# A change to a kernel

A Trainium2 kernel in raw Bass. Each change is traced through the code before it is run; then its result is given, and at the end why.

## The inputs

From the reference program:

~~~python
D_MODEL = 1024
BATCH = 1
SEQ = 512
DEPTH = 1
ROPE_THETA = 500000.0
EPS = 1e-6
Q_BLOCK = 128
NEG = -1e30
MLA_HEADS = 8
MLA_NOPE = 64
MLA_ROPE = 32
MLA_QK = MLA_NOPE + MLA_ROPE
MLA_V = 64
MLA_Q_LORA = 768
MLA_KV_LORA = 256
NSA_HEADS = 8
NSA_KV_GROUPS = 2
NSA_REP = NSA_HEADS // NSA_KV_GROUPS
NSA_HEAD = 64
NSA_ROT = NSA_HEAD // 4
CMP_LEN = 32
CMP_STRIDE = 16
CMP_HIDDEN = 256
SEL_LEN = 64
SEL_TOP = 8
SEL_Q_BLOCK = 64
WINDOW = 256
N_NSA_BRANCH = 3
FORCE_BONUS = 1e4
KV_W = NSA_KV_GROUPS * NSA_HEAD
N_BRANCH = 2
D_FF = -(-8 * D_MODEL // (3 * 256)) * 256
N_MOD = 6
IN_SIZES = (MLA_Q_LORA, MLA_KV_LORA, MLA_ROPE, NSA_HEADS * NSA_HEAD,
            KV_W, KV_W, KV_W, KV_W, KV_W, KV_W,
            NSA_HEADS * N_NSA_BRANCH, D_MODEL, D_MODEL)
D_IN = sum(IN_SIZES)
DEPTH_2 = 2
HEAD_DIM = 64
N_HEADS = D_MODEL // HEAD_DIM
N_HEADS_A = N_HEADS // 4
N_HEADS_B = N_HEADS // 4
N_HEADS_C = N_HEADS - N_HEADS_A - N_HEADS_B
WIDTH_A = N_HEADS_A * HEAD_DIM
def setup_inputs(seed=0):
    out = dict(first_inputs(seed))
    for name, value in second_inputs(seed + 1).items():
        if name != "x":
            out[name + "_2"] = value
    return out
def setup_inputs(seed=0):
    import zlib
    import numpy as np
    out = dict(_drawn_inputs(seed))
    spreads = {}
    factors = {'norm1_gain': 8.0,
     'mla_q_a_gain': 8.0,
     'mla_kv_a_gain': 8.0,
     'mla_q_gain': 8.0,
     'mla_k_gain': 8.0,
     'nsa_q_gain': 8.0,
     'nsa_kc_gain': 8.0,
     'nsa_ks_gain': 8.0,
     'nsa_kw_gain': 8.0,
     'cmp_pos_k': 8.0,
     'cmp_w1_k': 3.048,
     'cmp_w2_k': 3.172,
     'cmp_pos_v': 4.097,
     'norm2_gain': 7.092,
     'g_mix_2': 2.992,
     'lambda_k1_2': 4.108,
     'lambda_q2_2': 2.84,
     'g_diff_2': 42.848,
     'g_ffn_2': 7.945,
     'conv_b_2': 15.498,
     'g_final_2': 22.924}
    for name, (base, spread) in spreads.items():
        noise = np.random.default_rng([zlib.crc32(name.encode()), seed]).standard_normal(out[name].shape)
        drawn = base * np.exp(spread * noise) if base else spread * noise
        out[name] = __import__('jax').numpy.asarray(drawn.astype(out[name].dtype))
    for name, factor in factors.items():
        out[name] = (out[name] * factor).astype(out[name].dtype)
    return out
~~~

## The kernel

This version passes the check below. Parts that the changes do not touch are left out, as marked.

~~~python
import math
from contextlib import ExitStack
import numpy as np
import concourse.bass as bass
from concourse import mybir
D_MODEL, SEQ = 1024, 512
P = 128
KD = D_MODEL // P
TT = SEQ // P
LAYERS = 2
MLA_HEADS, MLA_NOPE, MLA_ROPE, MLA_V = 8, 64, 32, 64
MLA_QK = MLA_NOPE + MLA_ROPE
Q_LORA, KV_LORA = 768, 256
HEADS, GROUPS, HD = 8, 2, 64
REP = HEADS // GROUPS
# ... lines 16 to 32 left out
N_IN, N_TAIL, N_QB, N_KVB, N_GATE, N_OM, N_ON, N_WOUT = 8, 2, 3, 1, 8, 2, 2, 4
N_UP, N_DOWN, N_IN2 = D_FF // 128, FB // 2, 12
PER_LAYER = N_IN2 + N_WOUT + N_UP + N_DOWN
N_SLABS = (N_IN + N_TAIL + N_QB + N_KVB + N_GATE + N_OM + N_ON + N_WOUT + N_UP + N_DOWN
# ... lines 37 to 61 left out
def build(nc, xT_d, slabs_d, ada_d, c_d, cols_d, rows_d, consts_d, strips_d, pos_d, cpos_d,
# ... lines 63 to 65 left out
    ds = bass.ds
    ctx = ExitStack()
    with ctx:
        def sb(name, shape, dt=f32):
            return ctx.enter_context(nc.sbuf_tensor(name, shape, dt))
        def sem(name):
            return ctx.enter_context(nc.semaphore(name))
        xT = sb("xT", [P, KD, SEQ])
# ... lines 74 to 76 left out
        aux = sb("aux", [P, 2, D_MODEL])
# ... lines 78 to 93 left out
        def at(name, offset, shape, dt=f32):
            n = 4 * int(np.prod(shape[1:]))
            assert offset + n <= arena_size, (name, offset + n)
            return nc.alloc_sbuf_tensor_at(name, shape, dt, offset=arena_at + offset)
# ... lines 98 to 142 left out
        k_rope = at("k_rope", 89472, [P, 4, TT * MLA_ROPE // 2])
        qT_far = at("qT_far", 101248, [P, 2, SEQ])
# ... lines 145 to 150 stand in the diff
        OmT_lo = at("OmT_lo", 40960, [P, 4, SEQ], f32r)
        g_hi = at("g_hi", 70528, [P, KD, SEQ], f32r)
        g_lo = at("g_lo", 86912, [P, KD, SEQ], f32r)
        OnT_hi = at("OnT_hi", 70528, [P, 4, SEQ], f32r)
        OnT_lo = at("OnT_lo", 78720, [P, 4, SEQ], f32r)
# ... lines 156 to 169 stand in the diff
        T2a = at("T2a", 57344, [P, 8, SEQ])
        T2b = aux[:].rearrange("p a (b s) -> p (a b) s", s=SEQ)
        ring_2 = at("ring_2", 81920, [P, 9, SEQ])
        rope_2 = at("rope_2", 81920, [P, 4, 512])
        O2 = at("O2", 100352, [P, TT, D_MODEL])
# ... lines 175 to 180 left out
        PS = ctx.enter_context(nc.psum_tensor("PS", [P, 8, 512], f32))
# ... lines 182 to 190 left out
        ident, mean_w = const("ident"), const("mean")
        causal = const("causal")
# ... lines 193 to 202 left out
        hi_done, slab_split, slab_used = sem("hi_done"), sem("slab_split"), sem("slab_used")
        zero_ready = sem("zero_ready")
        ada_loaded = [sem("ada_loaded0"), sem("ada_loaded1")]
        ada_used = sem("ada_used")
        arrived = {"pe": sem("pe_arrived"), "act": sem("act_arrived"), "dve": sem("dve_arrived")}
        x_ready, sq_ready, mean_ready, root_ready = sem("x_ready"), sem("sq_ready"), sem("mean_ready"), sem("root_ready")
        pair_ready = sem("pair_ready")
        part_ready, part_hi, part_low = sem("part_ready"), sem("part_hi"), sem("part_low")
# ... lines 211 to 217 stand in the diff
        conv_started, conv_ready = sem("conv_started"), sem("conv_ready")
        heads_sq, heads_sum, heads_root = sem("heads_sq"), sem("heads_sum"), sem("heads_root")
# ... lines 220 to 231 left out
        c_valued, c_taken_act, c_taken_dve = sem("c_valued"), sem("c_taken_act"), sem("c_taken_dve")
# ... lines 233 to 237 left out
        mla_q_ready, mla_k_ready = sem("mla_q_ready"), sem("mla_k_ready")
        mla_turned, mla_act, mla_dve = sem("mla_turned"), sem("mla_act"), sem("mla_dve")
        attended = sem("attended")
# ... lines 241 to 248 left out
        def _(sp):
            def load_first_ada(q):
                sp.dma_start(ada_first[:, 4 * q:4 * q + 4, :], ada_d[4 * q:4 * q + 4].rearrange("c p f -> p c f")
                             ).then_inc(ada_first_loaded[q], 16)
# ... lines 253 to 261 stand in the diff
            sp.dma_start(crow[:], c_d.partition_broadcast(P)).then_inc(crow_loaded, 16)
            load_slab(0, 2)
            load_first_ada(0)
            sp.dma_start(xT[:], xT_d).then_inc(x_loaded, 16)
            load_first_ada(1)
            for dst, src in ((cols[:], cols_d), (consts[:], consts_d)):
                sp.dma_start(dst, src).then_inc(const_loaded, 16)
# ... lines 269 to 271 left out
            for dst, src in ((rows[:], rows_d.partition_broadcast(P)), (strip2[:], strips_d[0]),
# ... lines 273 to 277 left out
                sp.dma_start(dst, src).then_inc(rest_loaded, 16)
            def two_slabs(i):
# ... lines 280 to 306 stand in the diff
            first = KD * (4 + LAYERS)
            for k in range(0, KD, 2):
                sp.wait_ge(part_ready, first + k + 2)
                sp.dma_start(out_d[:, k:k + 2, :], t3[:, k:k + 2, :]).then_inc(stored, 16)
            sp.wait_ge(stored, 16 * KD // 2)
        @block.gpsimd
        def _(pool):
# ... lines 314 to 316 left out
            def split(slot, n, nth, first=False, piece=SLAB, size=SLAB):
                pool.wait_ge(slab_loaded[slot], 16 * nth + 16)
                if not first:
                    pool.wait_ge(slab_used, n - 1)
# ... lines 321 to 349 left out
            def mla_heads():
# ... lines 351 to 354 left out
                for t in (0, 2):
                    part = q_pe[:, t:t + 2]
# ... lines 357 to 360 left out
                pool.drain().then_inc(mla_q_ready, 1)
# ... lines 362 to 393 left out
        class Place:
            def __init__(self):
                self.meets = self.slab = self.drain = self.norms = self.bank = 0
# ... lines 397 to 423 left out
        def key_range(job, j):
            lo = max(0, j - 2) if job["window"] else 0
# ... lines 426 to 441 left out
        mla_jobs = [job(mla_q[h], mla_k[h], lambda kb, h=h: kv_x[:, kb, h, MLA_QK:],
                        O_mla[:, :, 64 * h:64 * h + 64], causal, turned_by=h + 1) for h in range(MLA_HEADS)]
        mla_turns = []
        for h in range(MLA_HEADS):
# ... lines 446 to 451 stand in the diff
            two_jobs.append(job(T2[:, h, :], T2[:, 8 + h // 2, :],
# ... lines 453 to 493 left out
        def turn_split(src, hi, lo, n, gains=None):
# ... lines 495 to 503 left out
        def _(pe):
            at_ = Place()
            meet = meeting("pe", pe, at_)
            def three(out, a_hi_, a_lo_, b_hi_, b_lo_, start, stop):
# ... lines 508 to 514 stand in the diff
                        pe.wait_ge(pair_ready, at_.pairs + 1)
                        at_.pairs += 1
                    else:
                        pe.wait_ge(sq_ready, KD * at_.norms + k + 1)
                    last = nc.tensor.matmul(PS[:, 0, :], mean_w, t[:, k, :], start=not residual and k == 0,
# ... lines 520 to 525 stand in the diff
                        pe.wait_ge(pair_ready, at_.pairs + 1)
                        at_.pairs += 1
                        nc.tensor.matmul(PS[:, 0, :], mean_w, t[:, 1, :], start=True, stop=False)
                return after
            def part_waits(n=KD):
                base = at_.part
                at_.part += n
                return lambda k: pe.wait_ge(part_low, base + k + 1)
            def slab_tokens(slot, hi, lo, k0, nk, n, banks, halves, start, stop, ready=None,
# ... lines 535 to 537 left out
                for k in range(nk):
# ... lines 539 to 548 left out
                    if k == nk - 1:
                        last.then_inc(slab_used, 1)
                    if between:
                        between(k)
            def chunk(bank0, ready=None, banks_ready=None, between=None, n=512):
                for s in (0, 1):
                    pe.wait_ge(slab_split, at_.slab + 1)
                    slab_tokens(at_.slab % 2, h_hi, h_lo, 4 * s, 4, n, bank0, 1, s == 0, s == 1, ready,
                                banks_ready if s == 0 else None,
                                (lambda k: between(4 * s + k)) if between else None)
                    at_.slab += 1
            def squares_mean(t, bank):
                pe.wait_ge(x_ready, at_.x + bank + 1)
                for k in (1, 3, 5, 6, 7):
                    if k < 6:
                        pe.wait_ge(pair_ready, at_.pairs + 1)
                        at_.pairs += 1
                    else:
                        pe.wait_ge(sq_ready, KD * at_.norms + k + 1)
                    last = nc.tensor.matmul(PS[:, bank, :], mean_w, t[:, k, :], start=k == 1, stop=k == 7)
                last.then_inc(mean_ready, 1)
                at_.norms += 1
            def input_tokens(hi, lo, n_chunks, t):
                low0 = KD * (at_.mixes)
# ... lines 573 to 579 stand in the diff
                        if not first:
                            pe.wait_ge(banks_drained, 2 * i + (at_.drain + par - 1))
                        elif par:
                            pe.wait_ge(tok_sum, at_.mixes + 1)
                        for s in (0, 1):
                            pe.wait_ge(slab_split, 4 * i + (at_.slab + 2 * par + s + 1))
# ... lines 586 to 592 stand in the diff
                at_.slab += 2 * n_chunks
# ... lines 594 to 600 stand in the diff
                for k, b in steps:
                    if ready and b == 0:
                        ready(k)
                    if bank_ready and k == 0:
                        bank_ready(b)
                    bs = slice(128 * b, 128 * b + 128)
                    last = three(PS[:, bank_of(b), :], wh[:, k, bs], wl[:, k, bs], hi_k(k), lo_k(k),
# ... lines 608 to 627 stand in the diff
                        kk = k0 + k
                        return (t[:, kk, :] if isinstance(kk, int)
# ... lines 630 to 636 stand in the diff
                one(par, base, 0, True, False)
                with pe.Fori(0, N_DOWN // 2 - 1) as i:
                    for s in (1, 2):
                        one((par + s) % 2, 2 * i + (base + s), 4 * i + 2 * s, False, False)
                for s in (N_DOWN - 2, N_DOWN - 1):
                    if s == N_DOWN - 1:
# ... lines 643 to 652 stand in the diff
                    if q >= 2:
                        pe.wait_ge(turned_dve, at_.turn_d - (2 if q == 2 else 0))
                    feature_slab_fill((par + q) % 2, q, at_.slab + q, g_hi, g_lo, ready if q == 0 else None)
# ... lines 656 to 660 left out
            def ffn_up():
                base, par, drained = at_.slab, at_.slab % 2, at_.ffn
                ready = part_waits()
# ... lines 664 to 672 stand in the diff
                    pair(i, 0, True)
                    pair(i, 1, True)
                pair(FB // 4, 0, True)
                at_.slab += N_UP
                at_.ffn += FB
            def turn(items, split=False, bank0=0, ready=None):
                counts = None if split else turned_counts(items)
                for n, it in enumerate(items):
                    src, w = it[0], (P if split else it[1])
# ... lines 682 to 686 left out
                    elif n >= 8:
                        _, _, acts, dves = items[n - 8]
# ... lines 689 to 701 left out
            def attend(jobs, ring, s_banks=S_BANKS, banks_ready=None, also=None):
                tiles = map_tiles(jobs)
                g0, m0 = at_.tile, at_.map
# ... lines 705 to 714 left out
                for step in range(n + VALUE_LAG):
                    if step < n:
                        m, j = tiles[step]
                        lo, nb = key_range(jobs[m], j)
# ... lines 719 to 731 left out
                    if 0 <= u < n:
                        m, j = tiles[u]
                        lo, nb = key_range(jobs[m], j)
# ... lines 735 to 742 left out
                    if 0 <= u < n:
                        m, j = tiles[u]
                        lo, nb = key_range(jobs[m], j)
# ... lines 746 to 790 left out
            def nsa_turn(n, bank):
                src = nsa_sources(n)
# ... lines 793 to 872 left out
            chunk(0, banks_ready=lambda tt: pe.wait_ge(cmp_dve if tt % 2 else cmp_act, tt // 2 + 1),
                  between=during_latents)
# ... lines 875 to 887 left out
            for s in range(N_QB):
                pe.wait_ge(slab_split, at_.slab + 1)
                slab_tokens(at_.slab % 2, c_hi, c_lo, 2 * s, 2, Q_LORA, 4, 2, s == 0, s == N_QB - 1,
                            ready=lambda k: pe.wait_ge(turned_dve, base + k + 1),
# ... lines 892 to 895 left out
            for tt in range(TT):
# ... lines 897 to 908 left out
                last.then_inc(kv_done if tt < TT - 1 else slab_used, 1)
# ... lines 910 to 917 left out
            def mla_turn(step):
                if step in mla_step:
                    n = mla_step[step]
                    if n < 2:
                        pe.wait_ge(mla_k_ready if n else mla_q_ready, 1)
                    if n > 0:
                        pe.wait_ge(mla_dve if n % 2 == 0 else mla_act, (n + 1) // 2)
                    src = mla_turns[n][0]
# ... lines 926 to 929 left out
            pe.drain().then_inc(attended, 1)
# ... lines 931 to 942 left out
            project(OmT_hi, OmT_lo, N_OM, lambda k: None, om_bank_ready)
# ... lines 944 to 950 stand in the diff
                at_.x += KD
# ... lines 952 to 954 left out
            for layer in range(LAYERS):
# ... lines 956 to 965 left out
                turn(o2_splits, split=True,
                     ready=lambda n: pe.wait_ge(diff_ready, layer + 1) if n == 6 else None)
                base = at_.turn_d - 8
# ... lines 969 to 975 stand in the diff
            at_ = Place()
            meet = meeting("act", act, at_)
            A = nc.scalar.activation
            def norm(t, hi, shift=None, residual=True):
                A(small[:, 8:9], eps_c, ACT.Sqrt)
# ... lines 981 to 987 stand in the diff
                act.wait_ge(mean_ready, at_.norms)
                at_.roots += 1
                A(t[:, KD, :], PS[:, 0, :], ACT.Sqrt, bias=eps_c).then_inc(root_ready, 1)
                if hi is not None:
                    high_parts(t, hi, shift)
            def high_parts(t, hi, shift=None):
                for k in range(KD):
                    act.wait_ge(part_ready, at_.part + k + 1)
                    if shift is None:
                        A(hi[:, k, :], t[:, k, :], ACT.Copy).then_inc(part_hi, 1)
                    else:
                        A(hi[:, k, :], t[:, k, :], ACT.Identity, bias=shift[:, k:k + 1]).then_inc(part_hi, 1)
                at_.part += KD
            def gained(t, hi, gain):
                A(small[:, 8:9], eps_c, ACT.Sqrt)
                for k in range(KD):
                    act.wait_ge(x_ready, at_.x + k + 1)
                    A(t[:, k, :], xT[:, k, :], ACT.Square).then_inc(sq_ready, 1)
                    A(hi[:, k, :], xT[:, k, :], ACT.Copy, scale=gain[:, k:k + 1]).then_inc(gain_hi, 1)
                at_.x += KD
                at_.norms += 1
                at_.mixes += 1
                act.wait_ge(tok_sum, at_.mixes)
                A(tok, tok, ACT.Sqrt, bias=eps_c).then_inc(tok_root, 1)
            def evacuate(dst, n_chunks):
                act.wait_ge(tok_inv, at_.mixes)
                with act.Fori(0, n_chunks // 2) as i:
                    for par in (0, 1):
                        act.wait_ge(slab_used, 4 * i + (at_.slab + 2 * par + 2))
# ... lines 1017 to 1020 left out
            def turn(items):
                for n, (_, w, acts, _) in enumerate(items):
                    if acts:
                        act.wait_ge(turned, at_.turn + n + 1)
                    for dst, scale in acts:
                        A(dst, PS[0:w, n % 8, :], ACT.Copy, scale=scale).then_inc(turned_act, 1)
                at_.turn += len(items)
            def turn_split_high(items, bank0=0):
                for n, (_, hi, lo, gain) in enumerate(items):
                    act.wait_ge(turned, at_.turn + n + 1)
                    A(hi, PS[:, (bank0 + n) % 8, :], ACT.Copy, scale=1.0 if gain is None else gain).then_inc(turned_act, 1)
# ... lines 1032 to 1034 left out
            def attend(jobs, ring, also=None):
# ... lines 1036 to 1038 left out
                for step in range(n + TURN_LAG):
                    if step < n:
                        m, j = tiles[step]
                        _, nb = key_range(jobs[m], j)
# ... lines 1043 to 1052 left out
                    if u >= 0 and tiles[u][1] != TT - 1:
                        _, nb = key_range(jobs[tiles[u][0]], tiles[u][1])
# ... lines 1055 to 1057 left out
                        A(turned_slot(ring, u, slice(0, 128 * nb)), PS[:, S_BANKS + u % PT_BANKS, 0:128 * nb],
                          ACT.Copy).then_inc(copied_act, 1)
# ... lines 1060 to 1065 left out
            act.wait_ge(part_ready, 1)
# ... lines 1067 to 1143 left out
            for r in (0, 1):
                act.wait_ge(c_valued, r + 1)
                A(*take_compressed(r), ACT.Copy).then_inc(c_taken_act, 1)
            act.wait_ge(slab_used, N_IN + N_TAIL)
            A(z_tail[:], PS[:, 0:4, 0:TAIL], ACT.Copy).then_inc(banks_drained, 1)
            act.drain()
            A(kw_sq[:], z_tail[:, :, 0:128], ACT.Square).then_inc(heads_sq, 1)
# ... lines 1151 to 1155 left out
            act.wait_ge(slab_used, at_.slab)
# ... lines 1157 to 1163 left out
            def take_kv(tt):
                if tt < TT - 1:
                    act.wait_ge(kv_done, tt + 1)
                else:
                    act.wait_ge(slab_used, at_.slab + N_KVB)
                src = PS[:, (4 + 2 * tt) % 8:(4 + 2 * tt) % 8 + 2, :].rearrange("p b f -> p (b f)").rearrange(
                    "p (h d) -> p h d", d=MLA_NOPE + MLA_V)
                A(kv_x[:, tt, :, 0:MLA_NOPE], src[:, :, 0:MLA_NOPE], ACT.Copy)
                A(kv_x[:, tt, :, MLA_QK:], src[:, :, MLA_NOPE:], ACT.Copy).then_inc(kv_taken, 1)
# ... lines 1173 to 1180 left out
            def mla_also(step):
                if step in (1, 2):
# ... lines 1183 to 1186 left out
                    A(m_sq[half][:, 0:2 * MLA_HEADS * MLA_NOPE].rearrange("p (t h d) -> p t h d", t=2, d=MLA_NOPE),
                      kv_x[:, 2 * half:2 * half + 2, :, 0:MLA_NOPE], ACT.Square).then_inc(mla_sq, 1)
# ... lines 1189 to 1192 left out
                if step - 1 in mla_step and mla_step[step - 1] % 2 == 0:
                    n = mla_step[step - 1]
                    act.wait_ge(mla_turned, n + 1)
                    A(mla_turns[n][1], PS[0:MLA_QK, 3, :], ACT.Copy, scale=q_gain[0:MLA_QK, :]).then_inc(mla_act, 1)
# ... lines 1197 to 1200 left out
            high_parts(t2, g_hi, mod[:, 0:KD])
            turn_split_high(om_splits, bank0=4)
            for q in range(N_GATE):
                act.wait_ge(slab_used, at_.slab + q + 1)
# ... lines 1205 to 1223 stand in the diff
                            last = A(t, PS[:, bank, :], ACT.Identity, scale=cols[:, ds(f + w, 1)],
# ... lines 1225 to 1233 stand in the diff
                            one(i, half, b)
                for b in (0, 1):
                    one(FB // 4, 0, b)
                at_.slab += N_UP + N_DOWN
                at_.ffn += FB
# ... lines 1239 to 1242 left out
            for layer in range(LAYERS):
# ... lines 1244 to 1251 left out
                A(sq_2[:], O2[:, :, 768:1024], ACT.Square).then_inc(diff_sq, 1)
# ... lines 1253 to 1261 left out
        def _(dve):
# ... lines 1263 to 1267 left out
            def low_part(k, t, hi, lo, shift=None):
                dve.wait_ge(part_hi, at_.part + k + 1)
                if shift is None:
                    V.tensor_tensor(lo[:, k, :], t[:, k, :], hi[:, k, :].bitcast(f32), ALU.subtract
                                    ).then_inc(part_low, 1)
                else:
                    V.scalar_tensor_tensor(out=lo[:, k, :], in0=t[:, k, :], scalar=shift[:, k:k + 1],
                                           in1=hi[:, k, :].bitcast(f32), op0=ALU.add, op1=ALU.subtract
                                           ).then_inc(part_low, 1)
            def norm(t, hi, lo, scale, shift=None, kept=None):
                at_.norms += 1
                at_.roots += 1
                dve.wait_ge(root_ready, at_.roots)
                inv = t[:, KD, :] if kept is None else kept[:]
                then(V.reciprocal(inv, t[:, KD, :]))
                scaled(t, hi, lo, inv, scale, shift)
            def scaled(t, hi, lo, inv, scale, shift=None):
                for k in range(KD + 1):
                    if k < KD:
                        V.scalar_tensor_tensor(out=t[:, k, :], in0=xT[:, k, :], scalar=scale[:, k:k + 1],
                                               in1=inv, op0=ALU.mult, op1=ALU.mult
                                               ).then_inc(part_ready, 1)
# ... lines 1290 to 1292 left out
            def banks(use):
                for b in range(8):
                    if b < 7:
                        dve.wait_ge(bank_done, at_.bank + b + 1)
                    else:
                        dve.wait_ge(slab_used, at_.slab)
                    use(b)
                at_.bank += 7
            def residual(n, t, factor=None, gained=None):
# ... lines 1302 to 1308 left out
                def use(k):
                    if factor is None:
                        i_ = V.tensor_tensor(xT[:, k, :], xT[:, k, :], PS[:, k, :], ALU.add)
                    else:
                        i_ = V.scalar_tensor_tensor(out=xT[:, k, :], in0=PS[:, k, :], scalar=factor[:, k:k + 1],
                                                    in1=xT[:, k, :], op0=ALU.mult, op1=ALU.add)
                    i_.then_inc(x_ready, 1)
# ... lines 1316 to 1322 stand in the diff
                banks(use)
                if gained is not None:
# ... lines 1325 to 1375 left out
            def scale_heads(x, inv, gain, d0=0):
# ... lines 1377 to 1379 left out
                part = x[:, :, :, d0:]
                then(V.tensor_tensor(part, part, gain[0:shape[0], d0:].unsqueeze(1).unsqueeze(1)
                                     .to_broadcast(list(part.shape)), ALU.mult))
            def attend(jobs, ring, s_banks=S_BANKS, also=None):
                tiles = map_tiles(jobs)
                g0, m0 = at_.tile, at_.map
                n = len(tiles)
                for step in range(n + TAKE_LAG):
                    if step < n:
                        m, j = tiles[step]
                        _, nb = key_range(jobs[m], j)
# ... lines 1391 to 1401 left out
                    if 0 <= u < n and tiles[u][1] == TT - 1:
                        _, nb = key_range(jobs[tiles[u][0]], tiles[u][1])
# ... lines 1404 to 1415 left out
            def finish(jb, m):
# ... lines 1417 to 1427 left out
                else:
                    for tt in range(TT):
                        V.scalar_tensor_tensor(out=jb["out"][:, tt, :], in0=o[:, tt, :], scalar=inv[:, tt:tt + 1],
                                               in1=jb["out"][:, tt, :], op0=ALU.mult, op1=ALU.add)
                    dve.drain().then_inc(out_used, 1)
            V.memset(small[:, 0:32], EPS)
            meet()
# ... lines 1435 to 1440 stand in the diff
                        dve.wait_ge(ada_loaded[s], 16 * i + 16)
                        modulate(aux[:, s, :], 2 * i + (2 * KD + s))
                        dve.drain().then_inc(ada_used, 1)
# ... lines 1444 to 1557 left out
            V.tensor_tensor(stats[:, 128:132], stats[:, 128:132], stats[:, 132:136], ALU.add).then_inc(latents_sum, 1)
# ... lines 1559 to 1564 left out
            for r in (2, 3):
                dve.wait_ge(c_valued, r + 1)
# ... lines 1567 to 1586 left out
            dve.wait_ge(slab_used, N_IN + N_TAIL + N_QB)
# ... lines 1588 to 1590 left out
            take_turned(REP + 1, 3)
            for half_ in (0, 1):
                dve.wait_ge(mla_sq, half_ + 1)
                V.tensor_reduce(out=stats[:, 144 + 16 * half_:160 + 16 * half_],
# ... lines 1595 to 1600 stand in the diff
                        V.tensor_reduce(out=stats[:, 176 + 16 * half_:192 + 16 * half_],
                                        in_=m_sq[half_][:, 0:2 * MLA_HEADS * MLA_NOPE].rearrange(
                                            "p (a d) -> p a d", d=MLA_NOPE), op=ALU.add, axis=AX.X)
# ... lines 1604 to 1614 left out
                    V.tensor_copy(mla_turns[n][1], PS[0:MLA_QK, 3, :]).then_inc(mla_dve, 1)
            attend(nsa_jobs + mla_jobs, ring_n, s_banks=3, also=mla_also)
# ... lines 1617 to 1623 stand in the diff
            turn_split_low(on_splits)
# ... lines 1625 to 1641 stand in the diff
                if layer is None:
                    norm(t3, f_hi, f_lo, sc2, sh2)
                else:
                    norm(t3, f_hi, f_lo, col("ffn", layer * KD, KD))
                f0 = at_.ffn
# ... lines 1647 to 1659 stand in the diff
                            for t, bank, fb in ((tg, 4 * half + b, 0), (tv, 4 * half + 2 + b, FB)):
                                w = COLS["conv_w"][0] + (layer * 3 + tap) * 2 * FB + fb
                                sh = 2 - tap
                                V.scalar_tensor_tensor(out=t[:, sh:], in0=PS[:, bank, 0:SEQ - sh],
                                                       scalar=cols[:, ds(f + w, 1)], in1=t[:, sh:],
                                                       op0=ALU.mult, op1=ALU.add)
                            last = dve.drain()
# ... lines 1667 to 1675 stand in the diff
                        for b in (0, 1):
                            one(i, half, b)
# ... lines 1678 to 1687 left out
            for layer in range(LAYERS):
                at_.slab += N_IN2
                drained = N_IN // 2 + 1 + N_GATE + 6 * layer
                for chunk, parts in enumerate((((0, 8, DIFF), (256, 8, DIFF)), ((256, 4, HD),), ((0, 4, HD),),
                                               ((0, 8, HD),), ((0, 8, HD),))):
                    dve.wait_ge(banks_drained, drained + chunk + 1)
# ... lines 1694 to 1743 left out
def host_arrays(a):
# ... lines 1745 to 1749 left out
    def slabs(w, k, n):
# ... lines 1751 to 1757 left out
    first = np.concatenate([qn, kc, vc, ks, vs, cq, ckv], 1)
# ... lines 1759 to 1814 left out
~~~

## The check

Each version is built for the chip and then run in the instruction-level simulator with its race detector on. The run must end, and the outputs must be finite and agree with the reference within bounds. A version can fail by a data race, a semaphore race, a deadlock, NaN or inf, wrong values, a read of memory that it has not written, or a refusal by the build. The simulator fills memory that was never written with NaN and refuses most reads of bytes that still belong to an earlier tile. The race detector takes semaphore waits and drains, with what follows from them, as order. Queue order serves between TensorE's matmuls and transposes, except in the row-tile case below; on another engine it does not order a compute instruction's write after an earlier compute instruction's read, whatever the distance. It also counts as data races, when nothing orders them, two engines on one PSUM bank and 32-partition quadrant, reads included; two matmuls from different row tiles of one tiling mode into one bank and quadrant; and two Pool instructions in which different Q7 cores both read or both write the same 16 partitions, the cores being counted from each operand's start partition. A wait on an engine's compute instruction covers its earlier compute instructions. Most reads of SBUF or PSUM bytes last written under another tensor's name are refused, padding included.

## Change 1, to the kernel above

~~~diff
--- before.py
+++ after.py
@@ -145,6 +145,7 @@
         kT_far = at("kT_far", 88960, [P, 4, SEQ])
         kT_near = aux[:].rearrange("p a (b s) -> p (a b) s", s=SEQ)
         O_mla = at("O_mla", 4992, [P, TT, MLA_HEADS * MLA_V])
+        ada_late = at("ada_late", 4992, [P, 2, D_MODEL])
         gate = at("gate", 0, [P, 2 * KD, SEQ])
         t2 = at("t2", 49152, [P, KD + 1, SEQ])
         OmT_hi = at("OmT_hi", 32768, [P, 4, SEQ], f32r)
@@ -156,14 +157,13 @@
         mrg = at("mrg", 86912, [P, KD, SEQ])
         m_hi = at("m_hi", 0, [P, KD, SEQ], f32r)
         m_lo = at("m_lo", 16384, [P, KD, SEQ], f32r)
-        mtmp = at("mtmp", 49152, [P, KD, SEQ])
         t3 = at("t3", 49152, [P, KD + 1, SEQ])
         f_hi = at("f_hi", 0, [P, KD, SEQ], f32r)
         f_lo = at("f_lo", 16384, [P, KD, SEQ], f32r)
         a_hi = at("a_hi", 32768, [P, FB, SEQ], f32r)
         a_lo = at("a_lo", 77824, [P, FB, SEQ], f32r)
         tg, tv = aux[:, 0, 0:SEQ], aux[:, 0, SEQ:2 * SEQ]
-        ta, tsg = aux[:, 1, 0:SEQ], aux[:, 1, SEQ:2 * SEQ]
+        tsg = aux[:, 1, 0:SEQ]
         z2 = at("z2", 32768, [P, 6, TT, 512])
         t4 = at("t4", 81920, [P, KD + 1, SEQ])
         T2 = at("T2", 0, [P, 16, SEQ])
@@ -211,7 +211,7 @@
         banks_drained, bank_done, bank_free = sem("banks_drained"), sem("bank_done"), sem("bank_free")
         act_low_ready, rotated, lam_summed = sem("act_low_ready"), sem("rotated"), sem("lam_summed")
         diff_sq, diff_sum, diff_root, diff_ready = sem("diff_sq"), sem("diff_sum"), sem("diff_root"), sem("diff_ready")
-        up_drained = sem("up_drained")
+        up_drained, up_first = sem("up_drained"), sem("up_first")
         silu_ready, prod_ready, act_hi_ready = sem("silu_ready"), sem("prod_ready"), sem("act_hi_ready")
         gain_hi, gain_low = sem("gain_hi"), sem("gain_low")
         tok_sum, tok_root, tok_inv = sem("tok_sum"), sem("tok_root"), sem("tok_inv")
@@ -253,9 +253,8 @@
             def load_slab(slot, n):
                 src = slabs_d[n] if isinstance(n, int) else slabs_d[ds(n, 1)].rearrange("o p f -> (o p) f")
                 sp.dma_start(raw[:, slot, :], src).then_inc(slab_loaded[slot], 16)
-            def load_ada(slot, n):
-                src = ada_d[n] if isinstance(n, int) else ada_d[ds(n, 1)].rearrange("o p f -> (o p) f")
-                sp.dma_start(aux[:, slot, :], src).then_inc(ada_loaded[slot], 16)
+            def load_ada(slot, n, home):
+                sp.dma_start(home[:, slot, :], ada_d[n]).then_inc(ada_loaded[slot], 16)
             def row_column(name):
                 a = ROWS[name][0]
                 return rows_d[a:a + MLA_NOPE].rearrange("(p o) -> p o", o=1)
@@ -280,27 +279,26 @@
                 for s in (0, 1):
                     sp.wait_ge(slab_split, 2 * i + (s - 1))
                     load_slab(s, 2 * i + s)
-            def some_ada(i, n, m0, first=None):
-                for k in range(n):
+            def some_ada(m0, home, first=None):
+                for k in range(KD):
+                    if m0 + k >= 2:
+                        sp.wait_ge(ada_used, m0 + k - 1)
                     if first and k < 2:
                         sp.wait_ge(*first)
-                    else:
-                        sp.wait_ge(ada_used, n * i + (m0 + k - 1))
-                    load_ada(k % 2, n * i + (2 * KD + m0 + k))
+                    load_ada(k % 2, 2 * KD + m0 + k, home)
             for s in (0, 1):
                 sp.wait_ge(slab_split, s + 1)
                 load_slab(s, s)
             gates0 = (N_IN + N_TAIL + N_QB + N_KVB) // 2
             with sp.Fori(2, gates0) as i:
                 two_slabs(i)
-            some_ada(0, KD, 0, first=(c_valued, REP))
+            some_ada(0, aux, first=(c_valued, REP))
             two_slabs(gates0)
             two_slabs(gates0 + 1)
-            some_ada(0, KD, KD, first=(attended, 1))
-            with sp.Fori(gates0 + 2, gates0 + 4) as i:
-                two_slabs(i)
-                some_ada(i, KD, -KD * gates0)
-            with sp.Fori(gates0 + 4, N_SLABS // 2) as i:
+            some_ada(KD, aux)
+            some_ada(2 * KD, ada_late, first=(mla_q_ready, 1))
+            some_ada(3 * KD, aux, first=(attended, 1))
+            with sp.Fori(gates0 + 2, N_SLABS // 2) as i:
                 two_slabs(i)
             sp.wait_ge(slab_split, N_SLABS - 2)
             load_slab(0, N_SLABS - 1)
@@ -446,6 +444,7 @@
             mla_turns.append((lambda tt, h=h: q_m[:, tt, MLA_QK * h:MLA_QK * h + MLA_QK], mla_q[h]))
             mla_turns.append((lambda tt, h=h: kv_x[:, tt, h, 0:MLA_QK], mla_k[h]))
         MLA_STEP0, MLA_STEPS = 30, 3
+        ADA_STEPS = [10 + 3 * k for k in range(KD)] + [35 + 4 * k for k in range(KD)]
         mla_step = {MLA_STEP0 + MLA_STEPS * n: n for n in range(2 * MLA_HEADS)}
         two_jobs = []
         for h in range(8):
@@ -508,7 +507,7 @@
                 nc.tensor.matmul(out, a_hi_, b_hi_, start=start, stop=False)
                 nc.tensor.matmul(out, a_hi_, b_lo_, start=False, stop=False)
                 return nc.tensor.matmul(out, a_lo_, b_hi_, start=False, stop=stop)
-            def norm(t, residual=True):
+            def norm(t, residual=True, warm=12):
                 ks = (3, 6, 7, 5) if residual else range(KD)
                 for k in ks:
                     if residual and k < 6:
@@ -520,6 +519,8 @@
                                             stop=k == ks[-1])
                 last.then_inc(mean_ready, 1)
                 at_.norms += 1
+                for _ in range(warm):
+                    nc.tensor.matmul(PS[:, 7, 0:256], ident, causal[:, 0:256], start=True, stop=True)
             def mean_of_first(t):
                 def after(b):
                     if b == KD - 2:
@@ -573,7 +574,7 @@
                 def ready(k):
                     pe.wait_ge(gain_low, low0 + k + 1)
                 def between(k):
-                    if k == 3:
+                    if k == 1:
                         squares_mean(t, 4)
                 def two(i, first):
                     for par in (0, 1):
@@ -586,7 +587,7 @@
                             slab_tokens((at_.slab + s) % 2, hi, lo, 4 * s, 4, 512, 4 * par, 1, s == 0, s == 1,
                                         ready if first and par == 0 else None,
                                         (lambda tt: pe.wait_ge(x_ready, at_.x + tt + 1)) if first and s == par == 0 else None,
-                                        between if first and s == par == 0 else None)
+                                        between if first and s == 1 and par == 0 else None)
                 two(0, True)
                 with pe.Fori(1, n_chunks // 2) as i:
                     two(i, False)
@@ -594,7 +595,7 @@
                 at_.drain += n_chunks
                 at_.mixes += 1
             def slab_features(slot, nk, n, hi_k, lo_k, bank_of, start, stop, ready=None, bank_ready=None,
-                              order=None, banks_signal=False, after=None):
+                              order=None, banks_signal=False, after=None, first_signal=None):
                 wh, wl = slab_view(w_hi, slot, nk, n), slab_view(w_lo, slot, nk, n)
                 steps = ([(k, b) for b in order for k in range(nk)] if order
                          else [(k, b) for k in range(nk) for b in range(n // 128)])
@@ -608,20 +609,26 @@
                                  start and k == 0, stop and k == nk - 1)
                     if banks_signal and k == nk - 1 and b < n // 128 - 1:
                         last.then_inc(bank_done, 1)
+                    if first_signal and k == nk - 1 and b == 0:
+                        last.then_inc(first_signal, 1)
                     if after and k == nk - 1:
                         after(b)
                 last.then_inc(slab_used, 1)
-            def project(hi, lo, n, ready, bank_ready=None, after=None):
+            def project(hi, lo, n, ready, bank_ready=None, after=None, by_bank=1):
                 for s in range(n):
                     pe.wait_ge(slab_split, at_.slab + 1)
                     slab_features(at_.slab % 2, 2, 1024, lambda k: hi[:, 2 * s + k, :], lambda k: lo[:, 2 * s + k, :],
                                   lambda b: b, s == 0, s == n - 1, ready=lambda k: ready(2 * s + k),
                                   bank_ready=bank_ready if s == 0 else None, banks_signal=s == n - 1,
-                                  order=range(KD) if s == n - 1 else None, after=after if s == n - 1 else None)
+                                  order=range(KD) if s == n - 1 or s < by_bank - 1 else None,
+                                  after=after if s == n - 1 else None)
                     at_.slab += 1
             def project_ffn(t, mean):
                 def bank_ready(b):
-                    pe.wait_ge(up_drained, at_.ffn - (2 if b >= 4 else 1 - b % 2))
+                    if b in (2, 3):
+                        pe.wait_ge(up_drained, at_.ffn - (3 - b))
+                    else:
+                        pe.wait_ge(act_low_ready, at_.ffn - (2 if b >= 4 else 1 - b))
                 def one(slot, n, k0, start, stop):
                     pe.wait_ge(slab_split, n + 1)
                     def part(t, k):
@@ -630,7 +637,7 @@
                                 else t[:, ds(kk, 1), :].rearrange("p o f -> p (o f)"))
                     slab_features(slot, 2, 1024, lambda k: part(a_hi, k), lambda k: part(a_lo, k),
                                   lambda b: b, start, stop, bank_ready=bank_ready if start else None,
-                                  order=(4, 5, 6, 7, 0, 2, 1, 3) if start else range(KD) if stop else None,
+                                  order=(4, 5, 6, 7, 2, 0, 3, 1) if start else range(KD) if stop else None,
                                   banks_signal=stop, after=mean_of_first(t) if stop and mean else None)
                 base, par = at_.slab, at_.slab % 2
                 pe.wait_ge(act_low_ready, at_.ffn - 2)
@@ -643,10 +650,11 @@
                         pe.wait_ge(act_low_ready, at_.ffn)
                     one((par + s) % 2, base + s, 2 * s, False, s == N_DOWN - 1)
                 at_.slab += N_DOWN
-            def feature_slab_fill(slot, quarter, n, hi, lo, ready=None):
+            def feature_slab_fill(slot, quarter, n, hi, lo, ready=None, first_signal=None):
                 pe.wait_ge(slab_split, n + 1)
                 slab_features(slot, 8, 256, lambda k: hi[:, k, :], lambda k: lo[:, k, :],
-                              lambda b: 2 * quarter + b, True, True, ready=ready)
+                              lambda b: 2 * quarter + b, True, True, ready=ready,
+                              order=(0, 1) if first_signal and not ready else None, first_signal=first_signal)
             def gates():
                 ready, par = part_waits(), at_.slab % 2
                 for q in range(4):
@@ -664,9 +672,9 @@
                 def pair(i, half, guarded):
                     for u in (0, 1):
                         if guarded:
-                            pe.wait_ge(up_drained, 4 * i + (drained + 2 * half - 2))
+                            pe.wait_ge(act_low_ready, 4 * i + (drained + 2 * half - 2))
                         feature_slab_fill((par + u) % 2, 2 * half + u, 4 * i + (base + 2 * half + u), f_hi, f_lo,
-                                          ready if not guarded and half == u == 0 else None)
+                                          ready if not guarded and half == u == 0 else None, up_first)
                 pair(0, 0, False)
                 pair(0, 1, False)
                 with pe.Fori(1, FB // 4) as i:
@@ -944,7 +952,7 @@
             project(OnT_hi, OnT_lo, N_ON, lambda k: None,
                     lambda b: pe.wait_ge(bank_free, at_.free + b + 1))
             project(m_hi, m_lo, N_WOUT, part_waits(),
-                    lambda b: pe.wait_ge(bank_free, at_.free + 8 + b + 1), mean_of_first(t3))
+                    lambda b: pe.wait_ge(bank_free, at_.free + 8 + b + 1), mean_of_first(t3), by_bank=2)
             at_.free += 16
             def mlp(t, mean=False):
                 norm(t3)
@@ -969,7 +977,7 @@
                 project(o_hi, o_lo, N_WOUT, lambda k: pe.wait_ge(turned_dve, base + k + 1),
                         lambda b: pe.wait_ge(turned_dve, base + b + 1), mean_of_first(t3))
                 mlp(t4 if layer < LAYERS - 1 else t3, mean=layer == LAYERS - 1)
-            norm(t3)
+            norm(t3, warm=0)
             meet()
         @block.scalar
         def _(act):
@@ -981,7 +989,8 @@
                 for k in range(KD):
                     if residual:
                         act.wait_ge(x_ready, at_.x + k + 1)
-                    A(t[:, k, :], xT[:, k, :], ACT.Square).then_inc(sq_ready, 1)
+                    A(PS[:, k, :] if residual and k in (0, 2, 4) else t[:, k, :], xT[:, k, :], ACT.Square
+                      ).then_inc(sq_ready, 1)
                 if residual:
                     at_.x += KD
                 at_.norms += 1
@@ -1205,19 +1214,28 @@
                 A(gate[:, 2 * q:2 * q + 2, :], PS[:, 2 * (q % 4):2 * (q % 4) + 2, :],
                   ACT.Sigmoid).then_inc(banks_drained, 1)
             turn_split_high(on_splits)
-            high_parts(mrg, m_hi)
+            for k in range(KD):
+                act.wait_ge(part_ready, at_.part + k + 1)
+                A(m_hi[:, k, :], PS[:, k, :] if k < 2 else mrg[:, k, :], ACT.Copy).then_inc(part_hi, 1)
+            at_.part += KD
             at_.slab += N_GATE + N_OM + N_ON + N_WOUT
             def mlp(layer):
                 norm(t3, f_hi, mod[:, 3 * KD:4 * KD] if layer is None else None)
                 fill0, f0 = at_.slab, at_.ffn
+                def filled(i, half, b, slabs):
+                    if b == 0:
+                        act.wait_ge(up_first, 4 * i + (f0 + 2 * half + slabs))
+                    else:
+                        act.wait_ge(slab_used, 4 * i + (fill0 + 2 * half + slabs))
                 def one(i, half, b):
                     f = 4 * i + (2 * half + b)
                     fi = ds(f, 1)
+                    g = PS[:, 4 * half + b, :]
                     if layer is None:
-                        act.wait_ge(slab_used, 4 * i + (fill0 + 2 * half + 1))
-                        A(tsg, PS[:, 4 * half + b, :], ACT.Silu).then_inc(silu_ready, 1)
+                        filled(i, half, b, 1)
+                        A(tsg, g, ACT.Silu).then_inc(silu_ready, 1)
                     else:
-                        act.wait_ge(slab_used, 4 * i + (fill0 + 2 * half + 2))
+                        filled(i, half, b, 2)
                         for t, bank, fb in ((tg, 4 * half + b, 0), (tv, 4 * half + 2 + b, FB)):
                             w = COLS["conv_w"][0] + (layer * 3 + 2) * 2 * FB + fb
                             c = COLS["conv_b"][0] + layer * 2 * FB + fb
@@ -1225,9 +1243,9 @@
                                      bias=cols[:, ds(f + c, 1)])
                         last.then_inc(conv_started, 1)
                         act.wait_ge(conv_ready, 4 * i + (at_.conv + 2 * half + b + 1))
-                        A(tsg, tg, ACT.Silu).then_inc(silu_ready, 1)
+                        A(g, tg, ACT.Silu).then_inc(silu_ready, 1)
                     act.wait_ge(prod_ready, 4 * i + (f0 + 2 * half + b + 1))
-                    A(a_hi[:, fi, :], ta, ACT.Copy).then_inc(act_hi_ready, 1)
+                    A(a_hi[:, fi, :], g.unsqueeze(1), ACT.Copy).then_inc(act_hi_ready, 1)
                 with act.Fori(0, FB // 4) as i:
                     for half in (0, 1):
                         for b in (0, 1):
@@ -1316,7 +1334,7 @@
                     if k in (3, 5, 7):
                         pair = k - 3
                         dve.wait_ge(sq_ready, KD * at_.norms + pair + 2)
-                        V.tensor_tensor(t[:, pair + 1, :], t[:, pair + 1, :], t[:, pair, :], ALU.add
+                        V.tensor_tensor(t[:, pair + 1, :], PS[:, pair, :], t[:, pair + 1, :], ALU.add
                                         ).then_inc(pair_ready, 1)
                     if gained is not None and k > 0:
                         gained_low(k - 1)
@@ -1435,6 +1453,11 @@
             def modulate(row_, n):
                 return V.scalar_tensor_tensor(out=row_, in0=row_, scalar=1.0, in1=crow[:], op0=ALU.mult,
                                               op1=ALU.mult, accum_out=mod[:, ds(n, 1)])
+            def modulate_one(k, home):
+                s = k % 2
+                dve.wait_ge(ada_loaded[s], 16 * (k // 2) + 16)
+                modulate(home[:, s, :], 2 * KD + k)
+                dve.drain().then_inc(ada_used, 1)
             def modulate_more(i0, i1):
                 with dve.Fori(i0, i1) as i:
                     for s in (0, 1):
@@ -1595,6 +1618,9 @@
                                 in_=m_sq[half_][:].rearrange("p (a d) -> p a d", d=MLA_QK), op=ALU.add, axis=AX.X
                                 ).then_inc(mla_sum, 1)
             def mla_also(step):
+                if step in ADA_STEPS:
+                    k = KD + ADA_STEPS.index(step)
+                    modulate_one(k, aux if k < 2 * KD else ada_late)
                 if step == 6:
                     for half_ in (0, 1):
                         dve.wait_ge(mla_sq, half_ + 3)
@@ -1617,7 +1643,7 @@
             meet()
             scaled(t2, g_hi, g_lo, inv_rms[:], sc1, sh1)
             turn_split_low(om_splits, bank0=4)
-            modulate_more(KD // 2, 2 * KD)
+            modulate_more(3 * KD // 2, 2 * KD)
             then(V.tensor_tensor(mod[:, 2 * KD:], mod[:, 2 * KD:], col("ada_b", 2 * KD, 4 * KD), ALU.add))
             then(V.scalar_tensor_tensor(out=sc2, in0=sc2, scalar=1.0, in1=col("norm2", 0, KD), op0=ALU.add,
                                         op1=ALU.mult))
@@ -1625,17 +1651,26 @@
             at_.slab = N_IN + N_TAIL + N_QB + N_KVB + N_GATE + N_OM
             def gate_mla(k):
                 V.tensor_tensor(mrg[:, k, :], PS[:, k, :], gate[:, k, :], ALU.mult).then_inc(bank_free, 1)
+            def merged_low(k, total):
+                dve.wait_ge(part_hi, at_.part + k + 1)
+                V.tensor_tensor(m_lo[:, k, :], total, m_hi[:, k, :].bitcast(f32), ALU.subtract).then_inc(part_low, 1)
             def gate_nsa(k):
-                V.tensor_tensor(mtmp[:, k, :], PS[:, k, :], gate[:, KD + k, :], ALU.mult).then_inc(bank_free, 1)
+                o = PS[:, k, :]
+                V.tensor_tensor(o, o, gate[:, KD + k, :], ALU.mult)
                 dve.drain()
-                V.tensor_tensor(mrg[:, k, :], mrg[:, k, :], mtmp[:, k, :], ALU.add).then_inc(part_ready, 1)
-                if k > 0:
-                    low_part(k - 1, mrg, m_hi, m_lo)
+                V.tensor_tensor(o if k < 2 else mrg[:, k, :], o, mrg[:, k, :], ALU.add).then_inc(part_ready, 1)
+                if k == 1:
+                    for j in (0, 1):
+                        merged_low(j, PS[:, j, :])
+                        dve.drain().then_inc(bank_free, 1)
+                if k > 1:
+                    dve.drain().then_inc(bank_free, 1)
             dve.wait_ge(banks_drained, N_IN // 2 + 1 + N_GATE)
             banks(gate_mla)
             at_.slab += N_ON
             banks(gate_nsa)
-            low_part(KD - 1, mrg, m_hi, m_lo)
+            for k in range(2, KD):
+                merged_low(k, mrg[:, k, :])
             at_.part += KD
             residual(N_WOUT, t3, gt1)
             def mlp(layer):
@@ -1647,13 +1682,16 @@
                 def one(i, half, b):
                     f = 4 * i + (2 * half + b)
                     n = 4 * i + (f0 + 2 * half + b + 1)
+                    g = PS[:, 4 * half + b, :]
                     dve.drain()
                     if layer is None:
-                        dve.wait_ge(slab_used, 4 * i + (at_.slab + 2 * half + 2))
+                        if b == 0:
+                            dve.wait_ge(up_first, 4 * i + (f0 + 2 * half + 2))
+                        else:
+                            dve.wait_ge(slab_used, 4 * i + (at_.slab + 2 * half + 2))
                         dve.wait_ge(silu_ready, n)
-                        V.tensor_tensor(ta, tsg, PS[:, 4 * half + 2 + b, :], ALU.mult)
+                        V.tensor_tensor(g, tsg, PS[:, 4 * half + 2 + b, :], ALU.mult).then_inc(prod_ready, 1)
                         dve.drain().then_inc(up_drained, 1)
-                        dve.drain().then_inc(prod_ready, 1)
                     else:
                         dve.wait_ge(conv_started, 4 * i + (at_.conv + 2 * half + b + 1))
                         for tap in (1, 0):
@@ -1667,9 +1705,10 @@
                         last.then_inc(conv_ready, 1)
                         dve.drain().then_inc(up_drained, 1)
                         dve.wait_ge(silu_ready, n)
-                        V.tensor_tensor(ta, tsg, tv, ALU.mult).then_inc(prod_ready, 1)
+                        V.tensor_tensor(g, g, tv, ALU.mult).then_inc(prod_ready, 1)
+                        dve.drain()
                     dve.wait_ge(act_hi_ready, n)
-                    V.tensor_tensor(a_lo[:, ds(f, 1), :], ta, a_hi[:, ds(f, 1), :].bitcast(f32), ALU.subtract
+                    V.tensor_tensor(a_lo[:, ds(f, 1), :], g.unsqueeze(1), a_hi[:, ds(f, 1), :].bitcast(f32), ALU.subtract
                                     ).then_inc(act_low_ready, 1)
                 with dve.Fori(0, FB // 4) as i:
                     for half in (0, 1):
~~~

### Trace

**Step 1. Inventory, in diff order.**
- `ada_late` is new at arena offset 4992, [P,2,1024] f32 = 8192 bytes, the same bytes as `O_mla` ([P,4,512] f32 = 8192).
- `mtmp` and `ta` are removed; `tsg` stays.
- Semaphore `up_first` is new.
- `load_ada` and `some_ada` take a home. Four rounds of 8 loads run: `aux`, `aux`, `ada_late`, `aux`.
- `ADA_STEPS` is 10,13,...,31 and 35,39,...,63.
- PE `norm` gains 12 warm matmuls into bank 7.
- `input_tokens` moves `squares_mean` from s=0, k=3 to the s=1 half, k=1.
- `slab_features` gains `first_signal`; `project` gains `by_bank`.
- `project_ffn` and `ffn_up` use `act_low_ready` for the gate banks.
- ACT `norm` writes the squares of k = 0, 2, 4 to PSUM when residual.
- ACT copies `m_hi` from PSUM for k < 2. In `mlp` the product lives in PSUM bank `4*half+b`.
- DVE `residual` pair add reads `PS[:, pair, :]`.
- DVE gets `modulate_one`, `merged_low`, a new `gate_nsa` and a PSUM product.

**Step 2. Ada ring counts.** Load m waits `ada_used` ≥ m-1 for m ≥ 2. Load 8 waits 7, so loads 0..6 are consumed, including slot 0's previous occupant 6. Load 16 waits 15, load 24 waits 23, load 31 waits 30. DVE waits `ada_loaded[s]` ≥ 16*(k//2)+16; for k=15 that is 128, the eighth load of slot 1. The final `modulate_more(12, 16)` handles 24..31. Counts agree.

**Step 3. Do the homes collide?** `kT_near` is a view of `aux`. The last `aux` modulation inside attention is at step 31. The earliest turned MLA key (n=1, turn step 33) is copied later by DVE, and each modulation ends in `dve.drain()`. The last `ada_late` use is step 63. `O_mla` is finished by MLA jobs, which follow the NSA jobs, but the NSA job list is left out, as is the earlier tenant of 4992. Nothing printed contradicts the placement.

**Step 4. Can step 10 deadlock?** `modulate_one(8)` needs load 8, which SP issues after `two_slabs(8)`, needing `slab_split` up to 16. The Pool order around `mla_heads` is left out, so this stays open.

**Step 5. Warm matmuls.** Bank 7 is written after `sq_ready` for k=7 in the residual case. That follows `x_ready` for k=7, hence DVE's read of bank 7. Later fills of bank 7 are on PE. `ident` and `causal` are constants beside `mean_w`; the causal width is in left-out lines.

**Step 6. Squares in PSUM, plain norm.** ACT writes `PS[:, 0, :]` after `x_ready` 1, so DVE has finished reading bank 0. DVE adds `PS[:, 0, :]` to `t[:, 1, :]` after `sq_ready` 2. PE's first mean matmul into bank 0 waits `pair_ready`, which that add increments. Banks 2 and 4 are refilled only after the mean, root and low parts. This path is ordered and gives squares; one PSUM and one SBUF input is legal on DVE.

**Step 7. Is the pair add used on another path?** `residual(n, t, factor=None, gained=None)` does the add for k in (3, 5, 7) with no test of `gained`; the next printed line is `if gained is not None and k > 0: gained_low(k - 1)`. So a gained residual also reads `PS[:, pair, :]`. ACT's partner there is `gained`, whose line is unchanged: `A(t[:, k, :], xT[:, k, :], ACT.Square)`. It leaves all squares in `t`. PE's partner `squares_mean` waits `pair_ready` and reads `t[:, 1, :]`, `t[:, 3, :]` and `t[:, 5, :]`, so these adds do feed it. On this path `PS[:, 0, :]` still holds the projection result, not a square. Token mean squares lose the squares of k = 0, 2, 4 and receive signed projection values instead.

**Step 8. Is that new PSUM read ordered with PE's next write?** DVE's relevant sequence is:
- use(0): read bank 0, `x_ready` 1.
- use(1): `x_ready` 2, then `gained_low(0)`, giving `gain_low` 1.
- use(3): `x_ready` 4, then the pair add reads bank 0 again.

After the down projection PE enters `input_tokens`. For par=0, s=0 its banks are 0..3. The guards are `pe.wait_ge(x_ready, at_.x + tt + 1)`, which for bank 0 is 1, `pe.wait_ge(gain_low, low0 + k + 1)`, which for k=0 is 1, and `slab_split`. Both DVE counts are met before use(3). `slab_split` comes from Pool, whose printed wait is `slab_used`, a PE count, and `slab_loaded`. Nothing orders the read at use(3) before the write of bank 0. Formerly the add read `t[:, 0, :]`, so `x_ready` 1 was enough to free bank 0.

**Step 9. Other banks.** Bank 2 is read again at use(5), yet its writer waits only `x_ready` 3. Bank 4 is read again at use(7). `squares_mean(t, 4)` waits `x_ready` 5 and the first `pair_ready` before its first matmul into bank 4; the third `pair_ready` is waited only before k=5. Moving `squares_mean` to the second half adds `gain_low` 6 through `ready(4 + k)`, and that count comes at use(6), still before the add at use(7). This pair is unordered as well. The Trainium skill's PSUM page says VectorE and TensorE on one bank and quadrant must be kept apart by a semaphore.

**Step 10. The gate merge.** `gate_nsa(1)` finishes both low parts before releasing banks 0 and 1. ACT reads `PS[:, k, :]` before `part_hi`, which `merged_low` waits. For k ≥ 2 the bank is released after a drain. The output projection's first slab runs by bank over parts 0 and 1, which are ready by then, so no cycle appears.

**Step 11. FFN banks.** `up_first` rises once per up slab, 22 per MLP, matching `at_.ffn += FB`. ACT reads g before `act_hi_ready`, and DVE's last read increments `act_low_ready`, which PE now waits. In `project_ffn`, value banks 2 and 3 keep `up_drained`. These close.

**Step 12. Weighing.** The gained residual has two faults. The wrong mean would show in the output comparison. The unordered re-read of banks 0, 2 and 4 exists on every schedule, since no semaphore chain covers it, and the race detector meets it during the run, at the first residual feeding `input_tokens`. The forecast is a data race in PSUM, with wrong values behind it.

Verdict before the run: it fails with a data race (chance of passing: 4 in 100).

### Result

The version failed with a data race.

~~~text
PsumBankConflict: PSUM bank conflict (core 0): PE WRITE(PS) and the earlier DVE READ(PS) both use PSUM bank 0, partitions 0-31, and nothing orders them: the earlier instruction is DVE instruction #674 and engine PE is only synchronized with DVE instructions through #670.
Prior Instruction I-12971 : DVE TensorTensor wait:S[sq_ready]>=18 out=[dt.float32@t4_108_set+512:[[4608, 128], [1, 512]]] in=[dt.float32@PS_set:[[4096, 128], [1, 512]], dt.float32@t4_108_set+512:[[4608, 128], [1, 512]]] op=AluOpType.add  update:S[pair_ready]++1
Current Instruction I-4268 :  PE Matmult wait:S[x_ready]>=9 out=[dt.float32@PS_set:[[4096, 128], [1, 512]]] in=[dt.float32r@w_hi_set+2048:[[4096, 128], [1, 512]], dt.float32r@f_hi_103_set:[[4096, 128], [1, 128]]] start_tensor_calc=True stop_tensor_calc=False tile_size=(128, 128) tile_position=(0, 0) 
~~~

## Why change 1 failed

Another version passed the same check. Against the failing version:

~~~diff
--- before.py
+++ after.py
@@ -559,12 +559,10 @@
                                 (lambda k: between(4 * s + k)) if between else None)
                     at_.slab += 1
             def squares_mean(t, bank):
-                pe.wait_ge(x_ready, at_.x + bank + 1)
+                pe.wait_ge(pair_ready, at_.pairs + 3)
+                at_.pairs += 3
                 for k in (1, 3, 5, 6, 7):
-                    if k < 6:
-                        pe.wait_ge(pair_ready, at_.pairs + 1)
-                        at_.pairs += 1
-                    else:
+                    if k > 5:
                         pe.wait_ge(sq_ready, KD * at_.norms + k + 1)
                     last = nc.tensor.matmul(PS[:, bank, :], mean_w, t[:, k, :], start=k == 1, stop=k == 7)
                 last.then_inc(mean_ready, 1)
@@ -576,6 +574,11 @@
                 def between(k):
                     if k == 1:
                         squares_mean(t, 4)
+                def drained(tt):
+                    if tt % 2 == 0:
+                        pe.wait_ge(pair_ready, at_.pairs + tt // 2 + 1)
+                    else:
+                        pe.wait_ge(x_ready, at_.x + tt + 1)
                 def two(i, first):
                     for par in (0, 1):
                         if not first:
@@ -586,7 +589,7 @@
                             pe.wait_ge(slab_split, 4 * i + (at_.slab + 2 * par + s + 1))
                             slab_tokens((at_.slab + s) % 2, hi, lo, 4 * s, 4, 512, 4 * par, 1, s == 0, s == 1,
                                         ready if first and par == 0 else None,
-                                        (lambda tt: pe.wait_ge(x_ready, at_.x + tt + 1)) if first and s == par == 0 else None,
+                                        drained if first and s == par == 0 else None,
                                         between if first and s == 1 and par == 0 else None)
                 two(0, True)
                 with pe.Fori(1, n_chunks // 2) as i:
@@ -1011,7 +1014,7 @@
                 A(small[:, 8:9], eps_c, ACT.Sqrt)
                 for k in range(KD):
                     act.wait_ge(x_ready, at_.x + k + 1)
-                    A(t[:, k, :], xT[:, k, :], ACT.Square).then_inc(sq_ready, 1)
+                    A(PS[:, k, :] if k in (0, 2, 4) else t[:, k, :], xT[:, k, :], ACT.Square).then_inc(sq_ready, 1)
                     A(hi[:, k, :], xT[:, k, :], ACT.Copy, scale=gain[:, k:k + 1]).then_inc(gain_hi, 1)
                 at_.x += KD
                 at_.norms += 1
~~~

`residual` now always reads `PS[:, pair, :]` in its pair add, but the `gained` path was not converted with it. In the message, `sq_ready>=18` is 8*2 + 0 + 2, the add for pair 0. It runs in use(3), into `t4`. PE's Matmult is the next `input_tokens` fill of bank 0 from the gained operand. It waits `x_ready>=9` = 8 + 0 + 1, signalled in use(0), and `gain_low` 1, signalled in use(1). Both precede the add, so PE is synchronized through #670 while the add is #674. Before the change the add read `t`, so `x_ready` freed the bank.

The deciding rule, two engines on one bank and quadrant needing an order, is in the check, the message and the PSUM page. The repair's `drained` makes banks 0 and 2 wait `pair_ready` 1 and 2, and `squares_mean` waits the third before writing bank 4. These waits order the adds, and through `sq_ready` also ACT's new PSUM writes: a cure. Separately, ACT's `gained` still put all squares in `t`, so the add mixed projection values into the mean; the last hunk cures that.

A chip would be harmed: the PSUM page reports collisions with wrong reads, and the wrong mean follows from the code whatever the timing.

The trace in hindsight. Step 8 decided it, naming the use(3) re-read of bank 0 against a fill guarded by `x_ready` and `gain_low`; the message confirms it at the first such residual (norm count 2, `x_ready` base 8). One detail of step 10 is false: `gate_nsa(1)` does not finish both low parts before it releases banks 0 and 1. Its loop over `j` increments `bank_free` after each low part, so bank 0 is released before low part 1 is computed. That order is still safe for bank 0, whose own low part is drained by then, and it does not touch the verdict. Step 7's wrong squares were not put to the test, because the run stopped at the race before any outputs were compared; the passing version lacks them, because its `gained` writes k = 0, 2, 4 to PSUM. Step 9's banks 2 and 4 were not run to a report; the passing version adds waits for both. The doubts in steps 3 and 4, and the `causal` width in step 5, rested on left-out lines. The shown repair leaves those parts alone and passes, which settles them for the simulator.

To carry over. When an intermediate moves from SBUF into an already read PSUM bank, check every path through the shared consumer: each producer must write the new place, and each next writer of the bank must wait for the new last read instead of the old release count.
